# A change to a kernel

A Trainium2 kernel in raw Bass. Each change is traced through the code before it is run; then its result is given, and at the end why.

## The inputs

From the reference program:

~~~python
D_MODEL = 2048
BATCH = 1
SEQ = 256
DEPTH = 1
CHUNK = 64
Q_BLOCK = 128
PLE_DIM = 256
FOX_HEADS = 8
FOX_HEAD_DIM = D_MODEL // 16
GLA_HEADS = 4
GLA_KEY_DIM = D_MODEL // 16
GLA_VAL_DIM = D_MODEL // 8
GLA_GATE_RANK = 16
GLA_GATE_TAU = 16.0
D_FF = ((8 * D_MODEL // 3 + 255) // 256) * 256
EPS = 1e-6
FOX_W = FOX_HEADS * FOX_HEAD_DIM
GLA_KW = GLA_HEADS * GLA_KEY_DIM
GLA_VW = GLA_HEADS * GLA_VAL_DIM
IN_SPLITS = (FOX_W, FOX_W, FOX_W, FOX_HEADS, GLA_KW, GLA_KW, GLA_VW, GLA_VW, GLA_GATE_RANK)
D_IN = sum(IN_SPLITS)
kernel_name = "hybrid_fox_gla_macaron_ple"
_drawn_inputs = setup_inputs
def setup_inputs(seed: int = 0) -> dict:
    key = jax.random.key(seed)
    ks = iter(jax.random.split(key, 32))
    f32 = jnp.float32
    def w(shape, fan_in):
        return jax.random.normal(next(ks), (DEPTH,) + shape, f32) * (fan_in ** -0.5)
    def gain(shape):
        return 1.0 + 0.05 * jax.random.normal(next(ks), shape, f32)
    def bias(shape, mean=0.0, std=0.01):
        return mean + std * jax.random.normal(next(ks), shape, f32)
    return {
        "x": jax.random.normal(next(ks), (BATCH, SEQ, D_MODEL), f32),
        "p": jax.random.normal(next(ks), (DEPTH, BATCH, SEQ, PLE_DIM), f32),
        "ffn1_norm": gain((DEPTH, D_MODEL)),
        "ffn1_w_gate": w((D_MODEL, D_FF), D_MODEL),
        "ffn1_w_up": w((D_MODEL, D_FF), D_MODEL),
        "ffn1_w_down": w((D_FF, D_MODEL), D_FF),
        "mix_norm": gain((DEPTH, D_MODEL)),
        "w_in": w((D_MODEL, D_IN), D_MODEL),
        "fox_forget_bias": bias((DEPTH, FOX_HEADS), mean=3.0, std=0.1),
        "gla_gate_up": w((GLA_GATE_RANK, GLA_KW), GLA_GATE_RANK),
        "gla_gate_bias": bias((DEPTH, GLA_KW)),
        "gla_head_norm": gain((DEPTH, GLA_VAL_DIM)),
        "w_branch_fox": w((FOX_W, D_MODEL), FOX_W),
        "w_branch_gla": w((GLA_VW, D_MODEL), GLA_VW),
        "w_merge_gate": w((D_MODEL, 2 * D_MODEL), D_MODEL),
        "b_merge_gate": bias((DEPTH, 2 * D_MODEL)),
        "w_out": w((D_MODEL, D_MODEL), D_MODEL),
        "ffn2_norm": gain((DEPTH, D_MODEL)),
        "ffn2_w_gate": w((D_MODEL, D_FF), D_MODEL),
        "ffn2_w_up": w((D_MODEL, D_FF), D_MODEL),
        "ffn2_w_down": w((D_FF, D_MODEL), D_FF),
        "ple_norm": gain((DEPTH, D_MODEL)),
        "w_ple_proj": w((PLE_DIM, D_MODEL), PLE_DIM),
        "w_ple_gate": w((D_MODEL, D_MODEL), D_MODEL),
        "final_norm": gain((D_MODEL,)),
    }
def setup_inputs(seed=0):
    import zlib
    import numpy as np
    out = dict(_drawn_inputs(seed))
    spreads = {}
    factors = {'fox_forget_bias': 43.144,
     'gla_gate_bias': 8.0,
     'gla_head_norm': 4.05,
     'b_merge_gate': 8.0,
     'ffn2_norm': 3.282,
     'ple_norm': 143.998}
    for name, (base, spread) in spreads.items():
        noise = np.random.default_rng([zlib.crc32(name.encode()), seed]).standard_normal(out[name].shape)
        drawn = base * np.exp(spread * noise) if base else spread * noise
        out[name] = __import__('jax').numpy.asarray(drawn.astype(out[name].dtype))
    for name, factor in factors.items():
        out[name] = (out[name] * factor).astype(out[name].dtype)
    return out
~~~

## The kernel

This version passes the check below. Parts that the changes do not touch are left out, as marked.

~~~python
from collections import namedtuple
from contextlib import ExitStack
import numpy as np
import concourse.bass as bass
from concourse import mybir
P = 128
F32 = mybir.dt.float32
F32R = mybir.dt.float32r
ALU = mybir.AluOpType
ACT = mybir.ActivationFunctionType
AX_X = mybir.AxisListType.X
TOK = 256
TT = TOK // P
D = 2048
KD = D // P
FF = 5632
PARTS = (4, 4, 3)
PLE = 256
HEADS = 8
DH = 128
GH = 4
DK = 128
# ... lines 23 to 25 left out
CHUNK = 64
EPS = 1e-6
COLS = 512
BK = 2
RING = 4
NEG = -3.0e38
FQ, FK, FV, GQ, GK, GV, GR = 0, 8, 16, 24, 28, 32, 40
SLABS = 48
# ... lines 34 to 41 left out
US, HS = 3, 3
QUADS = 4
TALL = 5
HID = 16
FULL = 2
# ... lines 47 to 49 left out
def ffn_pairs():
    pairs, j = [], 0
    for part, ups in enumerate(PARTS):
        kt0 = 4 * sum(PARTS[:part])
# ... lines 54 to 57 left out
PAIR = ffn_pairs()
PAIRS = len(PAIR)
# ... lines 60 to 83 left out
def steps_early(stage, k):
    pair = PAIR[stage[0].pair]
# ... lines 86 to 88 left out
def padded(n):
    return -(-n // RING) * RING
PHASES = {
    "ffn1": (2 * PAIRS, None), "project": (12, 8), "merge": (8, 8), "branch": (8, 4), "out": (4, 8),
    "ffn2": (2 * PAIRS, None), "ple": (4, 9),
}
PLE_GROUPS = (("E", 0, 0, "acc0"), ("E", 1, 1, "fox"), ("G", 0, 2, "acc2"), ("E", 2, 10, "fox"),
              ("G", 1, 11, "acc0"), ("E", 3, 19, "fox"), ("G", 2, 20, "acc2"), ("G", 3, 28, "acc0"))
TURNS = {"x": 8, "up1": 22, "down1": 8, "branch": 8, "out": 8, "up2": 22, "p": 1, "down2": 8}
def starts():
    block, group, b, g = {}, {}, 0, 0
    for name, (n, nb) in PHASES.items():
        block[name], group[name] = b, g
        b += n * nb if nb else padded(ffn_items(name)) + (FIRST_BLOCKS if name == "ffn1" else 0)
        g += n
    turn, t = {}, 0
    for name, n in TURNS.items():
        turn[name] = t
# ... lines 107 to 109 left out
def ring_order(stage_of_item, size, first):
    count = len(stage_of_item)
    skips = (size - 1 - first - (count - 1)) % size
    skip_at = [stage_of_item.index(i) for i in SKIP_STAGES[:skips]]
    order, at = [], first
# ... lines 115 to 121 left out
    counts, steps, stages, after = {"raw": [0] * TALL, "trio": [0] * US}, 0, {}, {}
    for name, first in FIRST.items():
# ... lines 124 to 130 left out
        slot, at, made, trio_of = 0, b0, [], {}
# ... lines 132 to 159 left out
        after[block[NEXT_OF[name]]] = (raw_free[0:2], split_after)
    return stages, after
def build(nc, x, x_turned, all_gains, p, ffn1_up, ffn1_w_down, w_in,
# ... lines 163 to 165 left out
    BLOCK, GROUP, TURN, END = starts()
# ... lines 167 to 174 left out
        first = blk - blk % RING
        return AFTER[first][1][blk % RING // 2] if first in AFTER else blk - RING + 1
    ADDED = {}
    for name, first in FIRST.items():
# ... lines 179 to 181 left out
    ROWS = {"down1": GROUP["ffn1"] + 2 * (PAIRS - 2), "out": GROUP["out"], "down2": GROUP["ffn2"] + 2 * (PAIRS - 2)}
# ... lines 183 to 187 left out
        first = (US + sum(down_shared(part) for part in range(len(PARTS)))) * (name == "ffn2")
# ... lines 189 to 191 left out
    with ExitStack() as ctx:
        def sb(name, shape, dt=F32):
            return ctx.enter_context(nc.sbuf_tensor(name, shape, dt))
        def shared(*views):
            size, made = 0, []
            for name, shape, dt in views:
                with nc.sbuf_tensor(name, shape, dt) as made_one:
# ... lines 199 to 210 left out
        x_hi, x_lo = x_both[:, 0:KD, :], x_both[:, KD:, :]
        slab_r, slab = shared(("slab_r", [P, SLABS, TOK], F32R), ("slab", [P, SLABS, TT, P], F32))
        gates, y_r, more1, more1_r = shared(("gates", [P, 8, TT, COLS], F32), ("y_r", [P, 2 * KD, TOK], F32R),
# ... lines 214 to 219 left out
        scratch = sb("scratch", [P, TT, COLS])
        ident = sb("ident", [P, P])
# ... lines 222 to 224 left out
        gains = sb("gains", [P, 4 * KD + 2])
# ... lines 226 to 237 left out
        qk_t = in_room(1024, 2 * TOK)
# ... lines 239 to 272 left out
        hid_full = slab[:, 2 * HID + 4 * HS:2 * HID + 4 * HS + 4, :, :].rearrange("p (u a) b c -> p u a (b c)", u=FULL)
# ... lines 274 to 278 left out
        log_a = gates[:, 7, :, :]
        thin_flat = gates[:, 6, :, :].rearrange("p t c -> p (t c)")
        thin_raw = thin_flat[:, 0:KD * THIN].rearrange("p (k c) -> p k c", k=KD)
        thin_w = y_r[:, 0:8, :].rearrange("p a (b c) -> p (a b) c", c=P)
        gate_up = gates[0:RANK + 1, 5, 0, :]
        down_t = gates[0:32, 5, 1, 0:TOK]
        embedding = ple_room[:, 0:4, :, :]
# ... lines 286 to 295 stand in the diff
        trio_full = [sem(f"trio_full{i}") for i in range(US)]
        steps_made, parts_copied, combined = sem("steps_made"), sem("parts_copied"), sem("combined")
# ... lines 298 to 303 left out
        read_out = sem("read_out")
        turned = sem("turned")
        turned_hi = sem("turned_hi")
        turned_lo = sem("turned_lo")
# ... lines 308 to 327 left out
        fox_turned, fox_qk, fox_biased, fox_scored = (sem(n) for n in ("fox_turned", "fox_qk", "fox_biased", "fox_scored"))
# ... lines 329 to 345 left out
        def _(sp):
            def slot_free(blk):
                first = blk - blk % RING
# ... lines 349 to 438 left out
        def _(pool):
# ... lines 440 to 522 left out
            pool.dma_start(p_tm, p[0, 0].rearrange("(t p) c -> p t c", p=P)).then_inc(tail_full, 16)
            pool.wait_ge(multiplied, BLOCK["ple"])
# ... lines 525 to 531 left out
        def _(act):
# ... lines 533 to 537 left out
            def split(blk, slot, full):
                act.wait_ge(raw_full[slot], 32 * full)
                if not isinstance(blk, int) or blk >= RING:
                    act.wait_ge(multiplied, split_after(blk) if isinstance(blk, int) else blk - RING + 1)
                nc.scalar.activation(w_hi[:, slot, :, :], raw[:, slot, :, :], ACT.Copy).then_inc(hi_split, 1)
            def splits(blk, j0, j1, full=None):
                for j in range(j0, j1):
                    if full is None:
# ... lines 546 to 561 stand in the diff
                if t == TT - 1:
                    made.then_inc(sumsq_done, 1)
            def square(c):
                for t in range(TT):
                    square_tile(c, t)
            def silu(after, name, pair):
                act.wait_ge(multiplied, after)
                banks = banks_of(name, pair)
                if UP_TURN[name] + 2 * PAIR[pair].n > TURNS["x"]:
                    act.wait_ge(turned, UP_TURN[name] + 2 * PAIR[pair].n - TURNS["x"])
                for ct in range(2):
                    for t in range(TT):
                        last = nc.scalar.activation(scratch[:, t, ct * TOK:(ct + 1) * TOK], banks[2 * ct + t][:, 0:TOK], ACT.Silu,
                                                    scale=rstd[:, t:t + 1])
# ... lines 576 to 588 left out
            def copy_parts(name, pair):
# ... lines 590 to 593 left out
                banks = banks_of(name, pair)
# ... lines 595 to 597 left out
                nc.scalar.activation(m5_copy, banks[2][:, :], ACT.Copy).then_inc(parts_copied, 1)
            split_sums_so_far = [0]
            def split_sums(name, pair, u):
                n = sum_number(name, pair, u)
                act.wait_ge(sums_made, n + 1)
                nc.scalar.activation(sums_of(pair, u)[0], m1_copy.rearrange("p (s c) -> p s c", s=4), ACT.Copy).then_inc(sums_hi, 1)
                split_sums_so_far[0] = n + 1
            def turn_hidden(name, pair):
# ... lines 606 to 615 stand in the diff
                    for k, it in enumerate(stage):
                        split_item(name, it)
                        if k == 0 and shared_units(name, i):
                            copy_parts(name, i)
                        if k == 1 and i > 0 and PAIR[i - 1].kind == "up":
# ... lines 621 to 627 left out
                        if k == turned_at(stage) and i > 0 and PAIR[i - 1].kind == "up":
# ... lines 629 to 632 left out
                            split_sums(name, i + 2, 1)
                        if i in LAST_UP and k == 3:
# ... lines 635 to 641 stand in the diff
            def turn_rows(name, c, hi, gain):
                act.wait_ge(read_out, ROWS[name] + c + 1)
# ... lines 644 to 650 stand in the diff
                    made.then_inc(turned_hi, 1)
                return made
            act.dma_start(x_t[:, 0:BK, :], x_turned[:, 0:BK, :]).then_inc(x_t_full[0], 16)
            act.dma_start(gains[:], all_gains).then_inc(gains_full, 16)
            act.wait_ge(warm_ready, 1)
            nc.scalar.activation(row_inv[:, 0:1], warm[:, 0:1], ACT.Copy)
            b = BLOCK["ffn1"]
            act.wait_ge(first_raw, 16)
            nc.scalar.activation(w_hi[:, 0, 0, :], raw[:, 0, 0, :], ACT.Copy).then_inc(first_hi, 1)
# ... lines 660 to 663 left out
            nc.scalar.activation(w_hi[:, 0, 1, :], raw[:, 0, 1, :], ACT.Copy).then_inc(hi_split, 1)
# ... lines 665 to 683 left out
            def project_out(after, bank, slab0, func=ACT.Copy):
                act.wait_ge(multiplied, after)
                for t in range(TT):
                    last = nc.scalar.activation(slab[:, bass.ds(slab0, 4), t, :],
                                                acc[bank + t][:, :].rearrange("p (s c) -> p s c", s=4),
                                                func, scale=rstd[:, t:t + 1])
# ... lines 690 to 708 left out
            nc.scalar.activation(thin_w[:, :, THIN_FOX:THIN_FOX + HEADS], thin_raw[:, :, 0:HEADS], ACT.Copy).then_inc(thin_hi_done, 1)
# ... lines 710 to 716 left out
            nc.scalar.activation(thin_rows[:], fox_bank[0][:, 0:TOK], ACT.Copy).then_inc(thin_copied, 1)
# ... lines 718 to 727 left out
            nc.scalar.activation(thin_rows[0:HEADS, :], fox_bank[0][0:HEADS, 0:TOK], ACT.Copy, scale=-1.0).then_inc(cum_copied, 1)
# ... lines 729 to 739 left out
            for t in range(TT):
                nc.scalar.activation(scratch[:, t, :], fox_bank[t][:, :], ACT.Exp, scale=1.0 / TAU)
            nc.scalar.activation(decay[:], turn_bank[0][:, 0:4 * GH], ACT.Exp, scale=1.0 / TAU).then_inc(suffix_exp, 1)
# ... lines 743 to 750 stand in the diff
                    last = nc.scalar.activation(probs[:, sl], probs[:, sl], ACT.Exp, bias=neg_max[:, n:n + 1],
                                                accum_out=row_sum[:, n:n + 1])
                last.then_inc(fox_exp, 1)
            def fox_probs_copy(head):
                act.wait_ge(fox_probs_turned, head + 1)
                nc.scalar.activation(probs_t[:], fox_bank[0][:, 0:3 * P], ACT.Copy).then_inc(fox_probs_t, 1)
            def fox_result(head):
                act.wait_ge(fox_mixed, head + 1)
                nc.scalar.activation(slab_r[:, FQ + head, :], fox_bank[1][:, 0:TOK], ACT.Copy).then_inc(fox_y_hi, 1)
            def gla_queries(pair):
                act.wait_ge(gla_q_turned, pair + 1)
                nc.scalar.activation(gq_t[:], turn_bank[0][:, :].rearrange("p (h c) -> p h c", h=2), ACT.Copy,
                                     scale=DK ** -0.5).then_inc(gla_q_ready, 1)
# ... lines 764 to 769 left out
            def gla_result(n):
# ... lines 771 to 773 left out
                for d in range(2):
                    s = GR + 4 * pair + d
                    last = nc.scalar.activation(slab_r[:, s:s + 3:2, t * P:(t + 1) * P], turned_y[:, :, d, :], ACT.Copy,
                                                scale=gains[:, 4 * KD + d:4 * KD + d + 1])
# ... lines 778 to 800 left out
            def gate_sigmoid(n):
                nc.scalar.activation(gates[:, n, :, :], gates[:, n, :, :], ACT.Sigmoid).then_inc(sigmoid_done, 1)
# ... lines 803 to 809 stand in the diff
                splits(start, 0, 2)
                if c == 0:
# ... lines 812 to 814 left out
                if c == 0:
                    fox_result(7)
                    act.wait_ge(read_out, GROUP["merge"] + 8)
# ... lines 818 to 841 left out
            def ple_gate(c):
                _, _, first, banks = next(x for x in PLE_GROUPS if x[:2] == ("G", c))
# ... lines 844 to 846 left out
                for t in range(TT):
                    nc.scalar.activation(scratch[:, t, :], ple_banks[banks][t][:, :], ACT.Sigmoid,
                                         scale=rstd[:, t:t + 1]).then_inc(sigmoid_done, 1)
            def ple_embedding(c):
                _, _, first, banks = next(x for x in PLE_GROUPS if x[:2] == ("E", c))
# ... lines 852 to 890 left out
            for t in range(TT):
                act.wait_ge(last_gate, t + 1)
                nc.scalar.activation(scratch[:, t, :], ple_banks[PLE_GROUPS[-1][3]][t][:, :], ACT.Sigmoid,
                                     scale=rstd[:, t:t + 1]).then_inc(sigmoid_done, 1)
# ... lines 895 to 902 left out
            act.dma_start(out_tm[:, 1, 0:COLS], h[:, 1, 0:COLS]).then_inc(stored, 16)
            act.wait_ge(out_ready_dve, 3 * TT)
            act.dma_start(out_tm[:, 1, COLS:2 * COLS], h[:, 1, COLS:2 * COLS]).then_inc(stored, 16)
        @block.vector
        def _(dve):
# ... lines 908 to 912 left out
            def split(blk, slot):
                dve.wait_ge(hi_split, blk + 1)
                nc.vector.tensor_tensor(w_lo[:, slot, :, :], raw[:, slot, :, :], w_hi[:, slot, :, :].bitcast(F32),
                                        ALU.subtract).then_inc(lo_split, 1)
# ... lines 917 to 934 stand in the diff
                nc.vector.tensor_scalar(meansq[:], meansq[:], 1.0 / D, EPS, ALU.mult, ALU.add).then_inc(meansq_done, 1)
            silus = [0]
            def hidden_out(name, pair):
                banks = banks_of(name, pair)
                for ct in range(2):
                    silus[0] += 1
                    dve.wait_ge(silu_done, silus[0])
                    for t in range(TT):
                        part = scratch[:, t, ct * TOK:(ct + 1) * TOK]
                        last = nc.vector.scalar_tensor_tensor(out=part, in0=banks[2 * ct + t][:, TOK:], scalar=rstd[:, t:t + 1],
                                                              in1=part, op0=ALU.mult, op1=ALU.mult)
                    last.then_inc(read_out, 1)
            def turn_hidden(name, pair):
# ... lines 948 to 956 stand in the diff
                for of, to in zip(raw_parts(name, it), lo_parts(name, it)):
                    n = of.shape[1]
                    last = nc.vector.tensor_tensor(to, of, hi_quad(name, it.quad)[:, at:at + n, :].bitcast(F32), ALU.subtract)
                    at += n
                last.then_inc(lo_split, item_counts(name, it))
            def make_steps(name, it):
# ... lines 963 to 970 left out
                nc.vector.tensor_tensor(t4, w21, q[:, 3, :], ALU.subtract).then_inc(steps_made, 1)
# ... lines 972 to 980 left out
            def make_sums(name, pair, u, hi=None, lo=None):
                if last_added[0] > 0:
                    dve.wait_ge(combined, last_added[0])
                if PAIR[pair].kind == "down":
                    first_up = sum(PARTS[:PAIR[pair].part])
                    dve.wait_ge(turned_lo, UP_TURN[name] + 2 * first_up + u + 1)
# ... lines 987 to 996 left out
                nc.vector.tensor_tensor(to[:, 3, :], a12, to[:, 1, :], ALU.subtract).then_inc(sums_made, 1)
                dve.wait_ge(sums_made, sum_number(name, pair, u) + 1)
            def split_sums(name, pair, u):
# ... lines 1000 to 1002 left out
                nc.vector.tensor_tensor(to_lo, m1_copy.rearrange("p (s c) -> p s c", s=4), to_hi.bitcast(F32),
                                        ALU.subtract).then_inc(sums_lo, 1)
                dve.wait_ge(sums_lo, n + 1)
            def add_rows(c, banks, factor):
                for t in range(TT):
                    rows = h[:, t, COLS * c:COLS * (c + 1)]
                    last = nc.vector.scalar_tensor_tensor(out=rows, in0=banks[t][:, :], scalar=factor,
                                                          in1=rows, op0=ALU.mult, op1=ALU.add)
                last.then_inc(read_out, 1)
            def rows_out(c, after, factor):
                dve.wait_ge(multiplied, after)
# ... lines 1014 to 1020 stand in the diff
                    for k, it in enumerate(stage):
                        if k + 1 < len(stage) and stage[k + 1].kind == "A" and not steps_early(stage, k + 1):
# ... lines 1023 to 1050 left out
                        if i in LAST_UP and k == 2:
                            u = shared_units(name, i + 1) - 1
                            make_sums(name, i + 1, u, slab_r[:, 0:HID, :], slab_r[:, HID:2 * HID, :])
                        if i + 1 in LAST_UP and k == sum_made_at(i) + 4 and shared_units(name, i + 2) == HS:
                            split_sums(name, i + 2, 1)
                        if i in LAST_UP and k == 3:
# ... lines 1057 to 1063 stand in the diff
                dve.wait_ge(half_done, 1 if name == "ffn1" else 2)
                add_rows(2, banks_of(name, PAIRS - 1)[0:2], 0.5)
            def x_part(kt):
                return nc.vector.scalar_tensor_tensor(out=x_lo[:, kt, :], in0=x_t[:, kt, :], scalar=gains[:, kt:kt + 1],
                                                      in1=x_hi[:, kt, :].bitcast(F32), op0=ALU.mult, op1=ALU.subtract)
# ... lines 1069 to 1078 left out
            dve.wait_ge(turned_hi, 1)
            x_part(1).then_inc(turned_lo, 1)
            for j in range(1, FIRST_BLOCKS):
                if j % 2 == 0:
                    unit = j // 2
                    dve.wait_ge(turned_hi, unit + 1)
                    x_part(BK * unit)
                    x_part(BK * unit + 1).then_inc(turned_lo, 1)
# ... lines 1087 to 1230 left out
            def branch_a_out(c, after):
# ... lines 1232 to 1235 left out
                last.then_inc(read_out, 1)
            def branch_b_out(c, after):
                dve.wait_ge(multiplied, after)
                dve.wait_ge(sigmoid_done, 2 * c + 2)
                for t in range(TT):
                    last = nc.vector.tensor_tensor(gates[:, 4 + c, t, :], acc[2 + t][:, :], gates[:, 4 + c, t, :], ALU.mult)
                after_own(last)
                nc.vector.tensor_tensor(gates[:, c, :, :], gates[:, c, :, :], gates[:, 4 + c, :, :], ALU.add).then_inc(read_out, 1)
# ... lines 1244 to 1250 stand in the diff
                splits(start, 0, 2)
                if c == 0:
# ... lines 1253 to 1290 left out
            def ple_out(c):
                dve.wait_ge(embedded, c + 1)
                columns = slice(COLS * c, COLS * (c + 1))
# ... lines 1294 to 1316 left out
            nc.vector.tensor_scalar(meansq[:], meansq[:], 1.0 / D, EPS, ALU.mult, ALU.add).then_inc(means_begun, 1)
            dve.wait_ge(means_begun, 1)
            for t in range(TT):
                rows = h[:, t, 3 * COLS:]
                dve.wait_ge(sigmoid_done, 8 + TT * 3 + t + 1)
                after_own(nc.vector.tensor_tensor(scratch[:, t, :], embedding[:, 3, t, :], scratch[:, t, :], ALU.mult))
                nc.vector.tensor_tensor(rows, rows, scratch[:, t, :], ALU.add).then_inc(final_rows, 1)
                dve.wait_ge(final_rows, t + 1)
                nc.vector.tensor_tensor(embedding[:, 3, t, :], rows, final_gain[:, 3 * COLS:], ALU.mult).then_inc(gained, 1)
# ... lines 1326 to 1328 left out
                for c in (2, 3, 1):
                    nc.vector.tensor_scalar(h[:, t, COLS * c:COLS * (c + 1)], embedding[:, c, t, :], rstd[:, t:t + 1],
                                            None, ALU.mult).then_inc(out_ready_dve, 1)
        @block.tensor
        def _(pe):
            def blocks(blk, bank, hi, lo, j0, j1, nb, slot0=None, tiles=None, banks=None):
                for j in range(j0, j1):
# ... lines 1336 to 1339 left out
                    for k in range(BK):
                        kt = BK * j + k
                        for t in range(TT):
                            tok = slice(t * P, (t + 1) * P)
                            to = (banks or acc[bank:bank + TT])[t][:, :]
                            nc.tensor.matmul(to, hi(kt)[:, tok], w_hi[:, slot, k, :], start=kt == 0, stop=False)
                            nc.tensor.matmul(to, hi(kt)[:, tok], w_lo[:, slot, k, :], start=False, stop=False)
                            last = nc.tensor.matmul(to, lo(kt)[:, tok], w_hi[:, slot, k, :], start=False,
                                                    stop=kt == BK * nb - 1)
                    last.then_inc(multiplied, 1)
            def bank_free(group):
# ... lines 1351 to 1377 stand in the diff
                nc.tensor.matmul(to, x, w_rest, start=False, stop=False, skip_group_check=primed)
                return nc.tensor.matmul(to, x_rest, w, start=False, stop=stop, skip_group_check=primed)
            def plain_part(name, it, ct, hi, lo, primed):
                banks, whole, rest = banks_of(name, it.pair), hi_quad(name, it.quad), lo_parts(name, it)[0]
                for k in range(BK):
                    for t in range(TT):
                        tok, kt = slice(t * P, (t + 1) * P), BK * it.unit + k
# ... lines 1385 to 1388 left out
            def shared_products(name, it, hi, lo):
                banks, whole = banks_of(name, it.pair), hi_quad(name, it.quad)
                rest = [part[:, n, :] for part in lo_parts(name, it) for n in range(part.shape[1])]
                first, second = BK * it.unit, BK * it.unit + 1
# ... lines 1393 to 1405 left out
            def tiles_of(first_turn):
                return lambda j: pe.wait_ge(turned_lo, first_turn + j + 1)
            hidden_of = of(slab_r, slab_r, 0, HID)
            def feed_forward(name, x_pair, first_rows=None, p_turn=False):
                down_turn = "down" + name[-1]
                for n, stage in enumerate(STAGES[name]):
# ... lines 1412 to 1416 left out
                    for k, it in enumerate(stage):
                        operand = x_pair if PAIR[it.pair].kind == "up" else hidden_of
                        pe.wait_ge(lo_split, it.at + 1)
                        if it.kind == "A":
                            if it.unit == 0 and i > 0:
                                pe.wait_ge(read_out, GROUP[name] + 2 * i)
                                if hidden_turned:
                                    pe.wait_ge(turned_lo, hidden_turned)
# ... lines 1425 to 1428 left out
                        if it.kind == "S":
                            if PAIR[i].kind == "down" and hidden_turned and it.unit >= PAIR[i].units - 2:
                                pe.wait_ge(turned_lo, hidden_turned)
# ... lines 1432 to 1440 left out
                            for ct in range(2):
                                if name == "ffn2" and n == 0 and k == 0:
                                    pe.wait_ge(read_out, GROUP[name] - 1 + ct)
                                if name == "ffn2" and n == 0 and ct == 0:
                                    pe.wait_ge(turned_lo, TURN["out"] + it.unit + 1)
# ... lines 1446 to 1450 left out
                            turn_hidden(name, i - 1)
                        if i == PAIRS - 1 and k == 1:
# ... lines 1453 to 1459 stand in the diff
                turn_rows(down_turn, 2)
            x_of = of(x_hi, x_lo)
            def first_tiles(kt, hi, w):
                for t in range(TT):
                    made = nc.tensor.matmul(acc[t][:, :], hi[:, kt, t * P:(t + 1) * P], w[:, 0, kt, :],
                                            start=kt == 0 and hi is x_hi and w is w_hi, stop=False)
# ... lines 1466 to 1476 left out
            pe.wait_ge(turned_hi, 1)
# ... lines 1478 to 1480 left out
            pe.wait_ge(turned_lo, 1)
            first_tiles(1, x_lo, w_hi).then_inc(multiplied, 1)
            for j in range(1, FIRST_BLOCKS):
                unit, ct = j // 2, j % 2
                pe.wait_ge(turned_lo, unit + 1)
                pe.wait_ge(lo_split, j + 1)
                for k in range(BK):
                    for t in range(TT):
                        tok, kt = slice(t * P, (t + 1) * P), BK * unit + k
# ... lines 1490 to 1518 left out
            for t in range(TT):
                to, rows = fox_bank[1][:, t * P:t * P + P // 2], thin_rows[:, t * P:(t + 1) * P]
# ... lines 1521 to 1541 left out
            nc.tensor.matmul(sums[:, P:TOK], log_f[:, 1, :], up_to[:], start=False, stop=True).then_inc(cum_mult, 1)
# ... lines 1543 to 1557 left out
            def fox_turn(head):
                if head > 0:
                    pe.wait_ge(fox_probs_t, head)
                else:
# ... lines 1562 to 1570 stand in the diff
                if head > 0:
                    pe.wait_ge(fox_y_lo, head)
                s0, s1 = fox_bank[1][:, 0:P], fox_bank[1][:, P:3 * P]
                nc.tensor.matmul(s0, qk_t[:, 0:P], qk_t[:, TOK:TOK + P], start=True, stop=True)
                nc.tensor.matmul(s1, qk_t[:, P:TOK], qk_t[:, TOK:], start=True, stop=True).then_inc(fox_scored, 1)
# ... lines 1576 to 1595 left out
            def gla_products(n):
# ... lines 1597 to 1603 left out
                for hh in range(2):
                    hd = 2 * pair + hh
                    for half in range(2):
                        rows = slice(half * CHUNK, (half + 1) * CHUNK)
# ... lines 1608 to 1610 left out
            def gla_read_states(n):
                t = n % 2
                pe.wait_ge(gla_state, 2 * n + 2)
                for hh in range(2):
                    for half in range(2):
                        rows = slice(half * CHUNK, (half + 1) * CHUNK)
# ... lines 1617 to 1630 left out
            for g in range(8):
                start, bank = b + 8 * g, 2 * (g % 2)
# ... lines 1633 to 1648 left out
                blocks(start, bank, *x_of, 6, 8, 8)
                fox_mix(g)
            b, g0 = BLOCK["branch"], GROUP["branch"]
            fox_of, gla_of = of(slab_r, slab_r, FQ, FK), of(slab_r, slab_r, GR, GV)
            def turn_merged(c):
# ... lines 1654 to 1660 stand in the diff
                tiles = (lambda j: pe.wait_ge(fox_y_lo, 2 * j + 2)) if c == 0 else None
                blocks(start, 0, *fox_of, 0, 2, 4, tiles=tiles)
# ... lines 1663 to 1674 left out
            for c in range(4):
                start, bank = b + 8 * c, 2 * (c % 2)
# ... lines 1677 to 1687 left out
            p_of = of(p_hi, p_lo)
            for kind, c, first, banks in PLE_GROUPS:
                start, at = BLOCK["ple"] + first, ple_banks[banks]
                if kind == "E":
                    if c == 0:
                        pe.wait_ge(turned_lo, TURN["p"] + 1)
                        bank_free(GROUP["ple"])
                    elif c > 1:
                        pe.wait_ge(embedded, c)
                    blocks(start, 0, *p_of, 0, 1, 1, banks=at)
                    if c == 1:
                        turn_rows("down2", 3)
                else:
                    if c == 1:
                        pe.wait_ge(embedded, 1)
                    if c > 1:
                        pe.wait_ge(sigmoid_done, 8 + TT * (c - 1))
                    blocks(start, 0, *y_of, 0, 8 if c < 3 else 4, 8, tiles=tiles_of(TURN["down2"]) if c == 0 else None,
                           banks=at)
            for t in range(TT):
                tok = slice(t * P, (t + 1) * P)
# ... lines 1709 to 1721 left out
def laid_out(inputs):
# ... lines 1723 to 1727 left out
    half = COLS // 2
    for ffn in ("ffn1", "ffn2"):
        both = np.stack([given[f"{ffn}_w_gate"][0].reshape(UNITS, BK, P, -1, 2, half),
                         given[f"{ffn}_w_up"][0].reshape(UNITS, BK, P, -1, 2, half)], axis=5)
# ... lines 1732 to 1748 left out
~~~

## The check

Each version is built for the chip and then run in the instruction-level simulator with its race detector on. The run must end, and the outputs must be finite and agree with the reference within bounds. A version can fail by a data race, a semaphore race, a deadlock, NaN or inf, wrong values, a read of memory that it has not written, or a refusal by the build. The simulator fills memory that was never written with NaN and refuses most reads of bytes that still belong to an earlier tile.

## Change 1, to the kernel above

~~~diff
--- before.py
+++ after.py
@@ -286,10 +286,18 @@
         final_gain = ple_room[:, 4:6, :, :].rearrange("p g t c -> p (g t c)")
         p_tm = slab[:, 12:14, :, :].rearrange("p a b c -> p (a b c)").rearrange("p (t c) -> p t c", t=TT)
         p_hi, p_lo = slab_r[:, 14:16, :], slab_r[:, 28:30, :]
-        acc = [ctx.enter_context(nc.psum_tensor(f"acc{i}", [P, COLS], F32)) for i in range(4)]
-        turn_bank = [ctx.enter_context(nc.psum_tensor(f"turn{i}", [P, COLS], F32)) for i in range(2)]
-        fox_bank = [ctx.enter_context(nc.psum_tensor(f"fox{i}", [P, COLS], F32)) for i in range(2)]
+        x_set = ctx.enter_context(nc.psum_tensor("acc", [P, 4, COLS], F32))
+        y_set = ctx.enter_context(nc.psum_tensor("turn", [P, 4, COLS], F32))
+        acc = [x_set[:, i, :] for i in range(4)]
+        turn_bank, fox_bank = [y_set[:, i, :] for i in range(2)], [y_set[:, 2 + i, :] for i in range(2)]
         x_banks, y_banks = acc, [*turn_bank, *fox_bank]
+        HALF = P // 2
+        def in_halves(ap):
+            return ap.rearrange("p (n h c) -> p h n c", h=2, c=HALF)
+        def turned_halves(banks, first, count):
+            return banks[:, :, HALF * first:HALF * (first + count)].rearrange("p h (n c) -> p h n c", c=HALF)
+        def set_of(name, pair):
+            return x_set if banks_of(name, pair) is x_banks else y_set
         def banks_of(name, pair):
             return x_banks if pair % 2 == 0 else y_banks
         tall_full = [sem(f"tall_full{i}") for i in range(TALL)]
@@ -546,16 +554,15 @@
                         split(blk + j, (blk + j) % RING, filled(blk + j))
                     else:
                         split(blk + j, j % RING, full + j // RING)
-            def turn_gained(t, hi, kt, gain):
+            def turn_gained(t, n, hi, kt, gain):
                 act.wait_ge(turned, t + 1 - TURNS["x"])
                 for k in range(2):
-                    last = nc.scalar.activation(hi[:, kt + k, :], turn_bank[t % 2][:, k * TOK:(k + 1) * TOK],
+                    last = nc.scalar.activation(in_halves(hi[:, kt + k, :]), turned_halves(y_set[:, 0:2, :], 4 * n + 2 * k, 2),
                                                 ACT.Copy, scale=gains[:, gain + kt + k:gain + kt + k + 1])
                 last.then_inc(turned_hi, 1)
-            def turn_plain(t, bank, out_ap):
+            def turn_plain(t, n, out_ap):
                 act.wait_ge(turned, t + 1 - TURNS["x"])
-                nc.scalar.activation(out_ap, turn_bank[bank][:, :].rearrange("p (k c) -> p k c", k=2), ACT.Copy)\
-                    .then_inc(turned_hi, 1)
+                nc.scalar.activation(in_halves(out_ap.rearrange("p k c -> p (k c)")), turned_halves(y_set[:, 0:2, :], 4 * n, 4), ACT.Copy).then_inc(turned_hi, 1)
             def square_tile(c, t):
                 made = nc.scalar.activation(scratch[:, t, :], h[:, t, COLS * c:COLS * (c + 1)], ACT.Square,
                                             accum_out=sumsq[:, t, c:c + 1])
@@ -606,10 +613,10 @@
                 for ct in range(2):
                     t = UP_TURN[name] + 2 * PAIR[pair].n + ct
                     act.wait_ge(turned, t + 1 - TURNS["x"])
-                    kt, bank = PAIR[pair].kt0 + 2 * ct, banks_of(name, pair)[2 * ct][:, :].rearrange("p (k c) -> p k c", k=2)
+                    kt, halves = PAIR[pair].kt0 + 2 * ct, turned_halves(set_of(name, pair)[:, 0:2, :], 4 * ct, 4)
                     if kt < BK * FULL:
-                        nc.scalar.activation(hid_full[:, kt // BK, :, :], bank, ACT.Copy)
-                    nc.scalar.activation(slab_r[:, kt:kt + 2, :], bank, ACT.Copy).then_inc(turned_hi, 1)
+                        nc.scalar.activation(in_halves(hid_full[:, kt // BK, :, :].rearrange("p k c -> p (k c)")), halves, ACT.Copy)
+                    nc.scalar.activation(in_halves(slab_r[:, kt:kt + 2, :].rearrange("p k c -> p (k c)")), halves, ACT.Copy).then_inc(turned_hi, 1)
             def feed_forward(name, normed, hi, gain, rows=None, p_turn=False):
                 for n, stage in enumerate(STAGES[name]):
                     i = FIRST[name] + n
@@ -635,7 +642,7 @@
                             split_sums(name, i + 1, shared_units(name, i + 1) - 1)
                         if i == PAIRS - 1 and k == 3:
                             if p_turn:
-                                turn_plain(TURN["p"], TURN["p"] % 2, p_hi)
+                                turn_plain(TURN["p"], 0, p_hi)
                             turn_rows("down" + name[-1], 0, hi, gain)
                         if i == PAIRS - 1 and k == 5:
                             turn_rows("down" + name[-1], 1, hi, gain)
@@ -644,7 +651,7 @@
                 act.wait_ge(sumsq_done, 4 * {"down1": 1, "out": 2, "down2": 3}[name] + c)
                 square(c)
                 for k in range(2):
-                    turn_gained(TURN[name] + 2 * c + k, hi, 4 * c + 2 * k, gain)
+                    turn_gained(TURN[name] + 2 * c + k, k, hi, 4 * c + 2 * k, gain)
             def x_part(kt):
                 made = nc.scalar.activation(x_hi[:, kt, :], x_t[:, kt, :], ACT.Copy, scale=gains[:, kt:kt + 1])
                 if kt % BK == BK - 1:
@@ -743,8 +750,8 @@
             splits(start, 7, 8)
             def fox_qk_copy(head):
                 act.wait_ge(fox_turned, head + 1)
-                nc.scalar.activation(qk_t[:, 0:TOK], fox_bank[0][:, 0:TOK], ACT.Copy, scale=DH ** -0.5)
-                nc.scalar.activation(qk_t[:, TOK:], fox_bank[0][:, TOK:], ACT.Copy).then_inc(fox_qk, 1)
+                nc.scalar.activation(in_halves(qk_t[:, 0:TOK]), turned_halves(y_set[:, 2:4, :], 4, 2), ACT.Copy, scale=DH ** -0.5)
+                nc.scalar.activation(in_halves(qk_t[:, TOK:]), turned_halves(y_set[:, 2:4, :], 6, 2), ACT.Copy).then_inc(fox_qk, 1)
             def fox_exponentials(head):
                 act.wait_ge(fox_max, head + 1)
                 for n, sl in enumerate((slice(0, P), slice(P, 3 * P))):
@@ -803,7 +810,7 @@
             def turn_merged(c):
                 for k in range(2):
                     t = TURN["branch"] + 2 * c + k
-                    turn_plain(t, t % 2, x_hi[:, 4 * c + 2 * k:4 * c + 2 * k + 2, :])
+                    turn_plain(t, k, x_hi[:, 4 * c + 2 * k:4 * c + 2 * k + 2, :])
             b = BLOCK["branch"]
             for c in range(4):
                 start = b + 8 * c
@@ -917,18 +924,22 @@
             def splits(blk, j0, j1, slot0=None):
                 for j in range(j0, j1):
                     split(blk + j, (blk + j) % RING if slot0 is None else (slot0 + j) % RING)
-            def turn_gained(t, hi, lo, kt, gain):
+            def turn_gained(t, n, hi, lo, kt, gain):
                 dve.wait_ge(turned_hi, t + 1)
                 for k in range(2):
-                    last = nc.vector.scalar_tensor_tensor(
-                        out=lo[:, kt + k, :], in0=turn_bank[t % 2][:, k * TOK:(k + 1) * TOK],
-                        scalar=gains[:, gain + kt + k:gain + kt + k + 1], in1=hi[:, kt + k, :].bitcast(F32),
-                        op0=ALU.mult, op1=ALU.subtract)
+                    for tok in range(TT):
+                        tokens = slice(tok * P, (tok + 1) * P)
+                        last = nc.vector.scalar_tensor_tensor(
+                            out=lo[:, kt + k, tokens].rearrange("p (h c) -> p h c", h=2),
+                            in0=y_set[:, 0:2, HALF * (4 * n + 2 * k + tok):HALF * (4 * n + 2 * k + tok + 1)],
+                            scalar=gains[:, gain + kt + k:gain + kt + k + 1],
+                            in1=hi[:, kt + k, tokens].bitcast(F32).rearrange("p (h c) -> p h c", h=2),
+                            op0=ALU.mult, op1=ALU.subtract)
                 last.then_inc(turned_lo, 1)
-            def turn_plain(t, bank, hi_ap, lo_ap):
+            def turn_plain(t, n, hi_ap, lo_ap):
                 dve.wait_ge(turned_hi, t + 1)
-                nc.vector.tensor_tensor(lo_ap, turn_bank[bank][:, :].rearrange("p (k c) -> p k c", k=2),
-                                        hi_ap.bitcast(F32), ALU.subtract).then_inc(turned_lo, 1)
+                nc.vector.tensor_tensor(in_halves(lo_ap.rearrange("p k c -> p (k c)")), turned_halves(y_set[:, 0:2, :], 4 * n, 4),
+                                        in_halves(hi_ap.bitcast(F32).rearrange("p k c -> p (k c)")), ALU.subtract).then_inc(turned_lo, 1)
             def mean_square(n):
                 dve.wait_ge(sumsq_done, 4 * n + 4)
                 after_own(nc.vector.tensor_reduce(meansq[:], sumsq[:], AX_X, ALU.add))
@@ -948,9 +959,10 @@
                 for ct in range(2):
                     t, kt = UP_TURN[name] + 2 * PAIR[pair].n + ct, PAIR[pair].kt0 + 2 * ct
                     dve.wait_ge(turned_hi, t + 1)
-                    nc.vector.tensor_tensor(slab_r[:, HID + kt:HID + kt + 2, :],
-                                            banks_of(name, pair)[2 * ct][:, :].rearrange("p (k c) -> p k c", k=2),
-                                            slab_r[:, kt:kt + 2, :].bitcast(F32), ALU.subtract).then_inc(turned_lo, 1)
+                    nc.vector.tensor_tensor(in_halves(slab_r[:, HID + kt:HID + kt + 2, :].rearrange("p k c -> p (k c)")),
+                                            turned_halves(set_of(name, pair)[:, 0:2, :], 4 * ct, 4),
+                                            in_halves(slab_r[:, kt:kt + 2, :].bitcast(F32).rearrange("p k c -> p (k c)")),
+                                            ALU.subtract).then_inc(turned_lo, 1)
             def split_item(name, it):
                 dve.wait_ge(hi_split, it.at + 1)
                 at = 0
@@ -1014,7 +1026,7 @@
                 add_rows(c, acc[2 * (c % 2):2 * (c % 2) + 2], factor)
             def turn_rows(name, c, hi, lo, gain):
                 for k in range(2):
-                    turn_gained(TURN[name] + 2 * c + k, hi, lo, 4 * c + 2 * k, gain)
+                    turn_gained(TURN[name] + 2 * c + k, k, hi, lo, 4 * c + 2 * k, gain)
             def feed_forward(name, hi, lo, next_hi, next_lo, gain, first_rows=None, later_rows=None, p_turn=False):
                 for n, stage in enumerate(STAGES[name]):
                     i = FIRST[name] + n
@@ -1057,7 +1069,7 @@
                             split_sums(name, i + 1, shared_units(name, i + 1) - 1)
                         if i == PAIRS - 1 and k == 3:
                             if p_turn:
-                                turn_plain(TURN["p"], TURN["p"] % 2, p_hi, p_lo)
+                                turn_plain(TURN["p"], 0, p_hi, p_lo)
                             turn_rows("down" + name[-1], 0, next_hi, next_lo, gain)
                         if i == PAIRS - 1 and k == 5:
                             turn_rows("down" + name[-1], 1, next_hi, next_lo, gain)
@@ -1244,7 +1256,7 @@
             def turn_merged(c):
                 for k in range(2):
                     t, kt = TURN["branch"] + 2 * c + k, 4 * c + 2 * k
-                    turn_plain(t, t % 2, x_hi[:, kt:kt + 2, :], x_lo[:, kt:kt + 2, :])
+                    turn_plain(t, k, x_hi[:, kt:kt + 2, :], x_lo[:, kt:kt + 2, :])
             b = BLOCK["branch"]
             for c in range(4):
                 start = b + 8 * c
@@ -1351,27 +1363,30 @@
                 pe.wait_ge(read_out, group - 1)
             def of(hi_tensor, lo_tensor, hi0=0, lo0=0):
                 return (lambda kt: hi_tensor[:, hi0 + kt, :]), (lambda kt: lo_tensor[:, lo0 + kt, :])
-            def turn(t, bank, tile):
-                if not isinstance(t, int) or t >= 2:
-                    pe.wait_ge(turned_lo, t - 1)
+            def turn_tiles(banks, n, tile):
+                for tok in range(TT):
+                    for half in range(2):
+                        rows = slice(half * HALF, (half + 1) * HALF)
+                        last = nc.tensor.transpose(banks[:, half, HALF * (2 * n + tok):HALF * (2 * n + tok + 1)],
+                                                   tile(tok)[rows], ident[rows, rows])
+                return last
+            def turn(t, n, tile):
+                if n == 0:
+                    pe.wait_ge(turned_lo, t)
                 for k in range(2):
-                    for tok in range(TT):
-                        at = k * TOK + tok * P
-                        last = nc.tensor.transpose(turn_bank[bank][:, at:at + P], tile(k, tok), ident[:])
+                    last = turn_tiles(y_set[:, 0:2, :], 2 * n + k, lambda tok: tile(k, tok))
                 last.then_inc(turned, 1)
             def turn_rows(name, c):
                 pe.wait_ge(read_out, ROWS[name] + c + 1)
                 for n in range(2):
                     t = TURN[name] + 2 * c + n
-                    turn(t, t % 2, lambda k, tok: h[:, tok, (4 * c + 2 * n + k) * P:(4 * c + 2 * n + k + 1) * P])
+                    turn(t, n, lambda k, tok: h[:, tok, (4 * c + 2 * n + k) * P:(4 * c + 2 * n + k + 1) * P])
             def turn_hidden(name, pair):
                 pe.wait_ge(read_out, GROUP[name] + 2 * pair + 2)
                 for ct in range(2):
                     for k in range(2):
-                        for tok in range(TT):
-                            at = k * TOK + tok * P
-                            last = nc.tensor.transpose(banks_of(name, pair)[2 * ct][:, at:at + P],
-                                                       scratch[:, tok, ct * TOK + k * P:ct * TOK + (k + 1) * P], ident[:])
+                        columns = slice(ct * TOK + k * P, ct * TOK + (k + 1) * P)
+                        last = turn_tiles(set_of(name, pair)[:, 0:2, :], 2 * ct + k, lambda tok: scratch[:, tok, columns])
                     last.then_inc(turned, 1)
             def product(to, x, x_rest, w, w_rest, start, stop, primed):
                 nc.tensor.matmul(to, x, w, start=start, stop=False, skip_group_check=primed)
@@ -1453,7 +1468,7 @@
                             if p_turn:
                                 pe.wait_ge(read_out, ROWS[down_turn] + 1)
                                 pe.wait_ge(tail_full, 16)
-                                turn(TURN["p"], TURN["p"] % 2, lambda k, tok: p_tm[:, tok, k * P:(k + 1) * P])
+                                turn(TURN["p"], 0, lambda k, tok: p_tm[:, tok, k * P:(k + 1) * P])
                             turn_rows(down_turn, 0)
                         if i == PAIRS - 1 and k == 3:
                             turn_rows(down_turn, 1)
@@ -1562,9 +1577,7 @@
                     pe.wait_ge(suffix_exp, 1)
                     pe.wait_ge(read_out, GROUP["project"] + 10)
                 for n, s in enumerate((FQ + head, FK + head)):
-                    for t in range(TT):
-                        at = n * TOK + t * P
-                        last = nc.tensor.transpose(fox_bank[0][:, at:at + P], slab[:, s, t, :], ident[:])
+                    last = turn_tiles(y_set[:, 2:4, :], 2 + n, lambda t: slab[:, s, t, :])
                 last.then_inc(fox_turned, 1)
             def fox_scores(head):
                 pe.wait_ge(fox_qk, head + 1)
@@ -1654,7 +1667,7 @@
                 pe.wait_ge(read_out, g0 + 2 * c + 2)
                 for n in range(2):
                     t = TURN["branch"] + 2 * c + n
-                    turn(t, t % 2, lambda k, tok: gates[:, c, tok, (2 * n + k) * P:(2 * n + k + 1) * P])
+                    turn(t, n, lambda k, tok: gates[:, c, tok, (2 * n + k) * P:(2 * n + k + 1) * P])
             for c in range(4):
                 start = b + 8 * c
                 bank_free(g0 + 2 * c)
~~~

### Trace

1. The hunks, in order.
- Banks: eight one-bank PSUM tensors become `x_set` and `y_set`, each [P, 4, COLS]. `acc`, `turn_bank` and `fox_bank` become one-bank views. Helpers `in_halves`, `turned_halves` and `set_of` are added.
- ACT `turn_gained` and `turn_plain`: reads cover both turn banks, at the columns chosen by `n`.
- ACT `turn_hidden`: reads banks 0 and 1 of the pair's set instead of bank `2 * ct`.
- ACT `p_turn`, `turn_rows`, `turn_merged`: pass `0` or `k` in place of a bank.
- ACT `fox_qk_copy`: reads columns 256:512 of both fox banks.
- DVE `turn_gained`, `turn_plain`, `turn_hidden` and their callers: the same layout; the gained form is split per token tile.
- PE `turn_tiles`, `turn`, `turn_rows`, `turn_hidden`, the p turn, `fox_turn`, `turn_merged`: each 128x128 transpose becomes two 64-row ones, in different banks. The wait in `turn` changes.

2. Space and bank identity. Each set is 4 * 512 * 4 = 8192 bytes per partition, and the two sum to 16 KiB, all of PSUM, as eight one-bank tensors did. Slice i is 2 KiB at a multiple of 2 KiB, so each matmul output such as `acc[t][:, :]` stays in one bank. This closes.

3. Are the half transposes legal and right? `nc.tensor.transpose(banks[:, half, ...], tile(tok)[rows], ident[rows, rows])` takes 64 partitions starting at 0 or 64, both allowed row tile starts, and identity block 0:64 or 64:128, which is a true identity. The output is [128, 64]. Half 0 goes to bank 0 and half 1 to bank 1. The Trainium skill (PSUM page) says different row tiles may not write one bank together. Here each row tile has its own bank, so that hazard is absent within PE.

4. Do the columns match the readers? In `turn`, k=0, tok=0, n=0 gives column 0; k=1, tok=1, n=1 gives 64 * 7 = 448. `turned_halves(..., 4 * n + 2 * k, 2)` starts at 64 * 6 = 384 for n=1, k=1 and covers tok 0 at 384 and tok 1 at 448. `in_halves` splits 256 tokens as (n h c) with n the token tile and h the half. Token 128 + 64 + 5 is n=1, h=1, c=5, which is bank 1, second block. The values match. `turn_plain` with count 4 orders blocks as 2k + tok, equal to the flattened `(k c)` order. Hidden: writer `2 * ct + k`, reader `4 * ct`; for ct=1 both start at column 256. Fox: writer `2 + n` gives 256 for q and 384 for k; readers `4, 2` and `6, 2` give the same. No wrong indexing is found.

5. Operands. ACT and DVE reads span two banks; the Trainium skill (advanced details) says one instruction may read several PSUM banks. The DVE `tensor_tensor` operands have three free dims (h, n, c), which fits three 3-D patterns if the partition dim is separate. `scalar_tensor_tensor` is kept to two free dims. Only in0 is in PSUM.

6. Waits in `turn`. Previously each turn waited `turned_lo >= t - 1`; now only n=0 waits, for `t`. For down1, t = 8 + 22 = 30, n=0 waits for 30, so all prior turns have been read. For c=1, t=32 waits 32. Could the stronger wait deadlock? The old n=1 turn, t=33, also waited 32, immediately afterwards, so nothing new is demanded of DVE. The p turn is t = 76 and waits 76; down2 starts at 77 and waits 77, which the p turn supplies. This closes against deadlock.

7. Now the n=1 turn. After n=0, `last.then_inc(turned, 1)` fires. ACT passes `act.wait_ge(turned, t + 1 - TURNS["x"])` and reads `y_set[:, 0:2, :]` columns 0:256. PE meets no wait in `turn(t, 1, ...)` and writes columns 256:512 of the same banks 0 and 1. With t=30 and 31: ACT waits for turned >= 23 and starts; PE is already transposing turn 31. The bytes are disjoint but the banks and quadrants are the same. Does anything order them? `if n == 0:` excludes the only wait, and the lambda only slices `h`. Nothing does. The old code put t=30 in `turn_bank[0]` and t=31 in `turn_bank[1]`, and t=32 waited for turned_lo 31, so PE never wrote a bank being read.

8. The same for ACT against DVE. After `turned_hi` for t=30, DVE reads columns 0:256 of both banks. ACT goes on to t=31 and reads columns 256:512 of both banks, waiting only on `turned`. The skill's PSUM page reports collisions for ScalarE reads with VectorE reads too, at disjoint columns. Unordered here.

9. `turn_hidden`. The entry wait `pe.wait_ge(read_out, GROUP[name] + 2 * pair + 2)` frees all four banks once. Then ct=0 writes columns 0:256 of banks 0 and 1 and increments `turned`; ct=1 writes columns 256:512 of banks 0 and 1 with no wait. ACT copies ct=0 meanwhile, and for kt < 4 it performs two copies, `hid_full` and `slab_r`. Formerly ct=0 was bank 0 and ct=1 bank 2. This occurs for the very first up pair of ffn1, before any row turn.

10. Fox. `fox_turn(head)` for head > 0 waits `fox_probs_t >= head` only. It now writes `fox_bank[1]` columns 256:512. The result of head - 1 is in `fox_bank[1][:, 0:TOK]`, read by ACT `fox_result`; `fox_scores` waits `fox_y_lo` before touching that bank, but the turn does not. Probability scores in columns 0:384 of bank 1 are produced after `fox_qk`, so the overlap with q in columns 256:384 is ordered. The place of the turn relative to `fox_mix(g)` in the PE loop is in left-out lines; on the printed waits another same-bank overlap is possible.

11. Does the surrounding code keep engines apart by bank? `silu` signals per ct with banks `2 * ct + t`, and `hidden_out` follows on those banks while ACT moves to the other two. That separation, and the old alternation of turn banks, are what this change removes. Disjoint columns do not satisfy the rule: the hardware neither arbitrates nor stalls.

12. Weighing. Layout, shapes, counts and deadlock checks close. The first fault met is step 9, PE writing ct=1 while ACT reads ct=0 in the same two banks, with steps 7 and 8 repeating it at each row turn. The missing order holds on every schedule. If the detector compared only bytes, disjoint columns would let the version pass, and the values are right. The forecast is a PSUM bank conflict reported as a data race.

Verdict before the run: it fails with a data race (chance of passing: 29 in 100).

### Result

The version failed with a data race.

~~~text
PsumBankConflict: PSUM bank conflict (core 0): Activation READ(acc) and the earlier PE WRITE(acc) both use PSUM bank 0, partitions 0-31, and nothing orders them: the earlier instruction is PE instruction #284 and engine Activation is only synchronized with PE instructions through #277.
Prior Instruction I-7627 :  PE Matmult out=[dt.float32@acc_set+448:[[2048, 128], [1, 64]]] in=[dt.float32@ident_set:[[128, 64], [1, 64]], dt.float32@scratch_set+896:[[1024, 64], [1, 128]]] start_tensor_calc=True stop_tensor_calc=True is_transpose=True tile_size=(64, 128) tile_position=(0, 0) 
Current Instruction I-1549 : ACT Activation wait:S[turned]>=1 out=[dt.float32@slab_set+11264:[[12288, 128], [64, 2], [128, 4], [1, 64]]] in=[dt.float32@acc_set:[[2048, 128], [512, 2], [1, 256]], 0, 1, 0] func=ActivationFunctionType.Copy 
~~~

## Trying a fix

Step 9 found this: turned>=1 releases the ACT copy of columns 0:256 while PE #284 writes column 448 of acc bank 0; ACT knows PE through #277. Steps 7, 8 and 10 need the same cure: both writes before both ACT reads before both DVE reads; fox returns to one bank.

~~~diff
--- before.py
+++ after.py
@@ -613,5 +613,5 @@
                 for ct in range(2):
                     t = UP_TURN[name] + 2 * PAIR[pair].n + ct
-                    act.wait_ge(turned, t + 1 - TURNS["x"])
+                    act.wait_ge(turned, t + 2 - ct - TURNS["x"])
                     kt, halves = PAIR[pair].kt0 + 2 * ct, turned_halves(set_of(name, pair)[:, 0:2, :], 4 * ct, 4)
                     if kt < BK * FULL:
@@ -651,4 +651,5 @@
                 act.wait_ge(sumsq_done, 4 * {"down1": 1, "out": 2, "down2": 3}[name] + c)
                 square(c)
+                act.wait_ge(turned, TURN[name] + 2 * c + 2 - TURNS["x"])
                 for k in range(2):
                     turn_gained(TURN[name] + 2 * c + k, k, hi, 4 * c + 2 * k, gain)
@@ -751,6 +752,6 @@
             def fox_qk_copy(head):
                 act.wait_ge(fox_turned, head + 1)
-                nc.scalar.activation(in_halves(qk_t[:, 0:TOK]), turned_halves(y_set[:, 2:4, :], 4, 2), ACT.Copy, scale=DH ** -0.5)
-                nc.scalar.activation(in_halves(qk_t[:, TOK:]), turned_halves(y_set[:, 2:4, :], 6, 2), ACT.Copy).then_inc(fox_qk, 1)
+                nc.scalar.activation(qk_t[:, 0:TOK], fox_bank[0][:, 0:TOK], ACT.Copy, scale=DH ** -0.5)
+                nc.scalar.activation(qk_t[:, TOK:], fox_bank[0][:, TOK:], ACT.Copy).then_inc(fox_qk, 1)
             def fox_exponentials(head):
                 act.wait_ge(fox_max, head + 1)
@@ -809,4 +810,5 @@
                 nc.scalar.activation(gates[:, n, :, :], gates[:, n, :, :], ACT.Sigmoid).then_inc(sigmoid_done, 1)
             def turn_merged(c):
+                act.wait_ge(turned, TURN["branch"] + 2 * c + 2 - TURNS["x"])
                 for k in range(2):
                     t = TURN["branch"] + 2 * c + k
@@ -959,5 +961,5 @@
                 for ct in range(2):
                     t, kt = UP_TURN[name] + 2 * PAIR[pair].n + ct, PAIR[pair].kt0 + 2 * ct
-                    dve.wait_ge(turned_hi, t + 1)
+                    dve.wait_ge(turned_hi, t + 2 - ct)
                     nc.vector.tensor_tensor(in_halves(slab_r[:, HID + kt:HID + kt + 2, :].rearrange("p k c -> p (k c)")),
                                             turned_halves(set_of(name, pair)[:, 0:2, :], 4 * ct, 4),
@@ -1026,4 +1028,5 @@
                 add_rows(c, acc[2 * (c % 2):2 * (c % 2) + 2], factor)
             def turn_rows(name, c, hi, lo, gain):
+                dve.wait_ge(turned_hi, TURN[name] + 2 * c + 2)
                 for k in range(2):
                     turn_gained(TURN[name] + 2 * c + k, k, hi, lo, 4 * c + 2 * k, gain)
@@ -1255,4 +1258,5 @@
                 nc.vector.tensor_tensor(gates[:, c, :, :], gates[:, c, :, :], gates[:, 4 + c, :, :], ALU.add).then_inc(read_out, 1)
             def turn_merged(c):
+                dve.wait_ge(turned_hi, TURN["branch"] + 2 * c + 2)
                 for k in range(2):
                     t, kt = TURN["branch"] + 2 * c + k, 4 * c + 2 * k
@@ -1578,5 +1582,7 @@
                     pe.wait_ge(read_out, GROUP["project"] + 10)
                 for n, s in enumerate((FQ + head, FK + head)):
-                    last = turn_tiles(y_set[:, 2:4, :], 2 + n, lambda t: slab[:, s, t, :])
+                    for t in range(TT):
+                        at = n * TOK + t * P
+                        last = nc.tensor.transpose(fox_bank[0][:, at:at + P], slab[:, s, t, :], ident[:])
                 last.then_inc(fox_turned, 1)
             def fox_scores(head):
~~~

Each two turns that share banks now pass PE, ACT and DVE as one batch. PE has no wait between them and ACT none on DVE, so the later counts cannot close a cycle. The p turn stands alone and keeps its own count. Fox regains its old bank order at the price of its half-row form. What remains is a bank conflict or wrong value behind the first fault, likely in left-out lines. Passing is favoured. Chance of passing: 76 in 100.

The patched version passed the check.

The run confirms that, in the simulator only, ordering both writes, both ACT reads and both DVE reads removes the one conflict that was reported. This cures the fault and gives up overlap between two turns of a batch. "Steps 7, 8 and 10 need the same cure" is false for step 10: fox got no such order but lost its half-row turns. That undo rests partly on left-out lines and was not tested alone.

## Why change 1 failed

The rule that decides is bank and quadrant, not address: disjoint columns of one PSUM bank in one quadrant still need an order between engines. The Trainium skill's PSUM page gives it and reports `PSUM_COLLISION`, status 1004 and wrong data for the colliding read, so a run on a chip can return wrong data if the accesses overlap. Before the change, `banks_of(name, pair)[2 * ct]` kept the two turns in banks 0 and 2.

The trace in hindsight. The forecast was right, and step 9 decided it. Step 11 is false in one claim: "That separation, and the old alternation of turn banks, are what this change removes". The change leaves `banks[2 * ct + t]` in `silu` and `hidden_out` as it was; only the turns lose their separation. The result settles step 12's doubt about a detector comparing only bytes. Steps 7 and 8 name further conflicts that no run reported, since the check stopped at the first; the patched version orders those turns too. Step 10 rested partly on left-out lines and stays unproved; the patched version turns in `fox_bank[0]` alone again.

To carry over. When a change spreads one tile over several PSUM banks and packs successive tiles side by side in their columns, check by bank and quadrant that the next tile's write is ordered against every read of the previous one, and that the reads of different engines are ordered too.
